# A change to a kernel

A Trainium2 kernel in raw Bass. Each change is traced through the code before it is run; then its result is given, and at the end why.

## The inputs

From the reference program:

~~~python
D_MODEL = 1024
BATCH = 1
SEQ = 256
DEPTH = 1
SSD_INNER = D_MODEL
SSD_HEAD_DIM = 64
SSD_HEADS = SSD_INNER // SSD_HEAD_DIM
SSD_GROUPS = 4
SSD_STATE = 128
SSD_CHUNK = 128
SSD_CONV = 4
SSD_BC = SSD_GROUPS * SSD_STATE
SSD_CONV_CH = SSD_INNER + 2 * SSD_BC
DT_MIN = 0.001
DT_MAX = 0.1
ATT_HEAD_DIM = 64
ATT_HEADS = D_MODEL // 128
ATT_INNER = ATT_HEADS * ATT_HEAD_DIM
Q_BLOCK = 128
N_GROUPS = 4
EXPERTS_PER_GROUP = 4
N_EXPERTS = N_GROUPS * EXPERTS_PER_GROUP
TOP_K = 2
EXPERT_FF = D_MODEL // 2
IN_SIZES = (SSD_INNER, SSD_CONV_CH, SSD_HEADS, ATT_INNER, ATT_INNER, ATT_INNER, ATT_HEADS, D_MODEL, D_MODEL)
N_IN = sum(IN_SIZES)
N_MOD = 6
DEEPNORM_ALPHA = (2 * DEPTH) ** 0.25
DEEPNORM_BETA = (8 * DEPTH) ** -0.25
LN_EPS = 1e-5
DEPTH_2 = 2
HEAD_DIM = 64
ROPE_THETA = 10000.0
NORM_EPS = 1e-6
QUERY_BLOCK = 128
N_MEM = 256
SWA_HEADS = 8
SWA_KV_HEADS = 2
SWA_WINDOW = 128
NSA_HEADS = 8
NSA_KV_GROUPS = 2
NSA_CMP_BLOCK = 32
NSA_CMP_STRIDE = 16
NSA_SEL_BLOCK = 64
def setup_inputs(seed=0):
    out = dict(first_inputs(seed))
    for name, value in second_inputs(seed + 1).items():
        if name != "x":
            out[name + "_2"] = value
    return out
def setup_inputs(seed=0):
    import zlib
    import numpy as np
    out = dict(_drawn_inputs(seed))
    spreads = {}
    factors = {'b_mod': 3.553,
     'conv_b': 5.441,
     'd_skip': 3.688,
     'ssd_norm_w': 4.55,
     'b_router_group': 6.046,
     'b_router_expert': 8.0,
     'swa_sinks_2': 3.651,
     'nsa_pe_k_2': 8.0,
     'mla_q_norm_2': 3.851,
     'norm_xattn_2': 3.464}
    for name, (base, spread) in spreads.items():
        noise = np.random.default_rng([zlib.crc32(name.encode()), seed]).standard_normal(out[name].shape)
        drawn = base * np.exp(spread * noise) if base else spread * noise
        out[name] = jnp.asarray(drawn.astype(out[name].dtype))
    for name, factor in factors.items():
        out[name] = (out[name] * factor).astype(out[name].dtype)
    return out
~~~

## The kernel

This version passes the check below. Parts that the changes do not touch are left out, as marked.

~~~python
import itertools
from contextlib import ExitStack
import numpy as np
import concourse.bass as bass
from concourse import mybir
F32 = mybir.dt.float32
F32R = mybir.dt.float32r
I32 = mybir.dt.int32
ALU = mybir.AluOpType
ACT = mybir.ActivationFunctionType
AX_X = mybir.AxisListType.X
P = 128
SEQ = 256
TB = SEQ // P
D = 1024
KD = D // P
# ... lines 17 to 22 left out
CONV_TILES = (D + 2 * SSD_GROUPS * SSD_N) // P
CONV_K = 4
# ... lines 25 to 28 left out
N_EXPERTS = N_GROUPS * PER_GROUP
FF = D // 2
KF = FF // P
GROUPED = 4
SLOT_TOKENS = P // 2
PAIRS = N_EXPERTS // 2
ROUNDS = SEQ // SLOT_TOKENS
PICKS = ROUNDS * N_EXPERTS + 2
ALPHA = float(2.0 ** 0.25)
LAYERS = 2
HEADS, HD = 8, 64
# ... lines 40 to 42 left out
MLA_Q, MLA_KV, MLA_QK, MLA_ROPE = 384, 256, 96, 32
XH, XD = 4, 128
# ... lines 45 to 52 left out
SLOTS = 3
SLOT = KD * HALF
G_MIX, G_XATTN, G_MEM, G_FFN, G_QN, G_KVN, G_PEK, G_PEV, G_END = (
    int(v) for v in np.cumsum([0, KD, KD, KD, KD, MLA_Q // P, MLA_KV // P, 16, 16]))
class Bank:
    def __init__(self, ap, full, free, given=0):
        self.ap, self.full, self.free, self.given = ap, full, free, given
        self.start, self.per, self.uses, self.total = {}, {}, {}, given
    def begin(self, part, per_round):
        self.part, self.start[part], self.per[part], self.uses[part] = part, self.total, per_round, {}
    def again(self):
        self.uses[self.part][0] = []
# ... lines 65 to 73 left out
    def nth(self, part, name, rnd=0):
        return self.start[part] + rnd * self.per[part] + self.uses[part][rnd if part == "layer" else 0].index(name) + 1
class Steps:
    def __init__(self, eng, sem):
        self.eng, self.sem, self.base, self.n, self.rnd, self.per = eng, sem, 0, 0, 0, 0
    def begin(self, rnd, per):
        self.n, self.rnd, self.per = 0, rnd, per
    def done(self, ins):
        ins.then_inc(self.sem, 1)
        self.n += 1
    def settle(self):
        self.eng.wait_ge(self.sem, self.base + self.rnd * self.per + self.n)
# ... lines 86 to 91 left out
        self.sem, self.parts, self.start, total = sem, {}, {}, 0
        for part, (rounds, names) in parts.items():
# ... lines 94 to 96 left out
    def at(self, part, name, rnd=0):
# ... lines 98 to 101 left out
MOD_CHUNKS = [f"mod{i}" for i in range(6 * D // HALF)]
# ... lines 103 to 107 left out
PAIR_CHUNKS = ["gate0", "gate1", "up0", "up1", "down0", "down1"]
# ... lines 109 to 126 left out
    done = sum(GATE_PARTS_AT[:n])
# ... lines 128 to 155 left out
    place, at, landed = {}, 0, [0] * SLOTS
    for part, (rounds, names) in PARTS.items():
# ... lines 158 to 168 left out
PLACE = place_chunks()
# ... lines 170 to 174 left out
def two_blocks(nc, t, out):
    with ExitStack() as ctx, nc.allow_non_contiguous_dma(reason="small vectors turned onto partitions"):
        def sb(name, shape, dt=F32):
            return ctx.enter_context(nc.sbuf_tensor(name, shape, dt))
        def sem(name):
            return ctx.enter_context(nc.semaphore(name))
# ... lines 181 to 183 left out
        h_rows_at = -(-nc.sbuf_base // 32) * 32
        h_rows = sb("h_rows", [P, TB, D])
        h_t_at = -(-nc.sbuf_base // 32) * 32
        h_t = sb("h_t", [P, KD, SEQ])
# ... lines 188 to 213 left out
        rt_s = sb("rt_s", [P, 24, TB, PER_GROUP])
        rt_m = sb("rt_m", [P, TB, N_EXPERTS])
# ... lines 216 to 222 stand in the diff
        var_in = sb("var_in", [P, TB])
        rstd = sb("rstd", [P, TB])
# ... lines 225 to 241 left out
        arena = sb("arena", [P, ARENA])
# ... lines 243 to 245 left out
        h_t_r = nc.alloc_sbuf_tensor_at("h_t_r", [P, KD, SEQ], F32R, offset=h_t_at)
        def view(at, *shape):
            n = int(np.prod(shape))
            assert at + n <= ARENA, (at, shape)
            v = arena[:, at:at + n]
            if len(shape) == 2:
                v = v.rearrange("p (a b) -> p a b", b=shape[1])
            elif len(shape) == 3:
                v = v.rearrange("p (a b c) -> p a b c", b=shape[1], c=shape[2])
            return v
        GATES_AT = 12 * D + CONV_TILES * (SEQ + CONV_K - 1) + TB * D
        at = 0
# ... lines 258 to 261 left out
        conv = view(at, CONV_TILES, SEQ)
        ssd_y = view(at + CONV_TILES * SEQ, TB, D)
# ... lines 264 to 278 stand in the diff
        alpha_ident = view(at + 5 * D + 192, 1, P)
        at += 6 * D
# ... lines 281 to 312 left out
        at = 0
# ... lines 314 to 352 left out
        at = S_AT + 3072
# ... lines 354 to 360 left out
        def view_r(name, at, *shape):
            return nc.alloc_sbuf_tensor_at(name, [P, *shape], F32R, offset=arena_at + at * 4)
        early_places = view_r("early_w0", QT_AT + SLOT, SLOT), view_r("early_w1", QT_AT, SLOT)
        late_places = view_r("late_w0", 0, SLOT), view_r("late_w1", LAT_AT, SLOT)
        early_small = view_r("early_w2", QT_AT - 2816, SLOT // 2)
        high_w = {name: late_places[(i + 1) % 2] for i, name in enumerate(SPLIT)}
        high_w["gu1"] = view_r("gu_w", 2 * PW + KD * SEQ, SLOT)
# ... lines 368 to 371 left out
                                                                  (fourth, second), ("in5", first), ("g0", second))})
# ... lines 373 to 379 stand in the diff
        in_proj = nc.alloc_sbuf_tensor_at("gate_w1", [P, TB, PW], F32R, offset=arena_at)
        in_gates = nc.alloc_sbuf_tensor_at("gate_w0", [P, TB, 3 * D], F32R, offset=arena_at + TB * PW * 4)
        gate_high_w = [in_gates[:, :, 5 * HALF:], in_proj[:, :, 0:HALF], in_proj[:, :, C_BQ:C_BQ + HALF], view_r("gate_w3", QT_AT - 2816 + 1024, TB, HALF)[:, :, :]]
        ROT_AT, KT_AT = QT_AT - 2816, QT_AT + 2048
        o_low = {"a": view_r("oa_low", LAT_AT - 1024, KF, SEQ), "b": view_r("ob_low", SLOT, KF, SEQ), "c": view_r("oc_low", ROT_AT, KF, SEQ)}
        o_high = {"a": view_r("oa_high", ROT_AT + 1024, KF, SEQ), "b": view_r("ob_high", KT_AT, KF, SEQ), "c": view_r("oc_high", KT_AT + 1024, KF, SEQ)}
        o_low["x"], o_high["x"] = o_low["a"], o_high["a"]
        mg_high, mem_high, hf_high = (view_r(name, v, KD, SEQ) for name, v in (("mg_high", ROT_AT), ("mem_high", KT_AT + 3072), ("hf_high", QT_AT)))
# ... lines 388 to 396 left out
        G, BANKS = (G0, G1), {"G0": G0, "G1": G1, "S": S, "P": PT, "O": O, "X": X}
# ... lines 398 to 429 left out
        M0, M1, MO, MX = (Bank(b.ap, sem(f"expert_{n}_full"), sem(f"expert_{n}_free"), given)
# ... lines 431 to 455 left out
        odd_up_landed = sem("odd_landed_up0")
# ... lines 457 to 462 stand in the diff
        x_ready = Named(sem("x_ready"), mid=(1, ["x0", "x1"]), layer=(LAYERS, ["ffn0", "ffn1"]))
# ... lines 464 to 466 left out
        squares = Named(sem("squares"), first=(1, ["gy0", "gy1"]), layer=(LAYERS, norms), last=(1, ["out0", "out1"]))
        var_ready = Named(sem("var_ready"), first=(1, ["h", "gy0", "gy1", "ln1_0", "h2_0", "ln1_1", "h2_1"]), mid=(1, ["ln2"]), layer=(LAYERS, norms), last=(1, ["out0", "out1"]))
        rstd_ready = Named(sem("rstd_ready"), first=(1, ["h", "gy0", "gy1", "ln1_0", "h2_0", "ln1_1", "h2_1"]), mid=(1, ["ln2"]), layer=(LAYERS, norms), last=(1, ["out0", "out1"]))
# ... lines 470 to 481 left out
        def chunk(eng, part, name, rnd=0):
            slot, count, per = PLACE[part, name]
            eng.wait_ge(landed[slot], count + rnd * per)
# ... lines 485 to 489 left out
        def gate_number(name, q, rnd):
# ... lines 491 to 496 stand in the diff
            def claim(b, name, rnd=0):
                v = b.turn(name, rnd)
                if not (isinstance(v, int) and v == 0):
                    pe.wait_ge(b.free, v)
# ... lines 501 to 565 left out
            def score_step(part, step, q, kk, rnd=0):
# ... lines 567 to 570 left out
                for i in range(heads_of(step)) if kind in ("mla", "x") else (0, 2, 1, 3):
                    half, pr = divmod(i, 2)
                    if kind in ("mla", "x"):
                        head, lo, n = heads_of(step) * pp + i, 0, MLA_QK if kind == "mla" else XD
                        ins = pe.matmul(s4[:, i, 0:nk], q[0:n, head, qb * P:(qb + 1) * P], kk[0:n, head, 0:nk], start=True, stop=True)
                        continue
                    lo, pair = HD * half, 2 * pp + pr
# ... lines 578 to 635 left out
            def mod_strips(i):
# ... lines 637 to 643 left out
                for k in range(KD):
                    lanes = slice(32 * (k % 4), 32 * (k % 4) + 32)
# ... lines 646 to 850 left out
            pe.matmul(X.ap[:, 16:32], upto, picked[:, 1, :], start=False, stop=True)
            pe.matmul(X.ap[:, 32:48], ones, picked[:, 0, :], start=True, stop=False)
# ... lines 853 to 868 stand in the diff
                    for tb, b in enumerate((S, PT)):
                        for i, part in enumerate((pair_high, pair_low)):
# ... lines 871 to 873 left out
                            ins.then_inc(b.full if half else half_joined, 1)
# ... lines 875 to 881 stand in the diff
                b.end(1)
# ... lines 883 to 898 stand in the diff
                for kind, b in enumerate((M0, M1)):
# ... lines 900 to 909 stand in the diff
                claim(M0, "hid", q)
                for k in range(KF):
                    ins = pe.transpose(M0.ap[:, k * P:(k + 1) * P], expert_t[:, 0, k * P:(k + 1) * P], ident[:, :])
                ins.then_inc(M0.full, 1)
                claim(M1, "turned", q)
                pe.wait_ge(pick_g_ready, q + 1)
                for tb in range(TB):
                    pe.transpose(M1.ap[:, tb * P:(tb + 1) * P], pick_g[:, tb, :], ident[:, :])
# ... lines 918 to 930 stand in the diff
                                            start=k == 0, stop=k == KF - 1)
                    ins.then_inc(y.full, 1)
            even_w = [[keys(pair_w[e], KD, HALF)[:, k, :] for k in range(KD)] for e in range(2)]
# ... lines 934 to 948 stand in the diff
            def gain_columns(l):
# ... lines 950 to 964 left out
            for l in range(LAYERS):
# ... lines 966 to 1244 left out
                def down(k, tb, half, w, c):
# ... lines 1246 to 1271 left out
        def _(sync):
            last = [None] * SLOTS
            def sources(part, name, rnd):
                def cols(w, lo, n):
# ... lines 1276 to 1297 left out
                w, lo, n = {"qb": ("mla_w_q_b_2", 0, HEADS * MLA_QK), "kvb": ("mla_w_kv_b_2", 0, D), "bra": ("w_br_a_2", 0, D),
# ... lines 1299 to 1302 left out
            def load(part, name, rnd=0):
                slot, before = PLACE[part, name][0], last[PLACE[part, name][0]]
                if before:
                    where, use = used[before[0], before[1]]
                    if isinstance(where, Bank):
                        sync.wait_ge(where.full, where.nth(before[0], use, before[2]))
                    else:
                        sync.wait_ge(where, use(before[2]))
# ... lines 1311 to 1323 left out
            def load_expert(name, p):
# ... lines 1325 to 1327 left out
                sync.dma_start(keys(pair_w[j], w.shape[1], w.shape[2]), w).then_inc(expert_landed[j], 16)
            for name in FIRST_CHUNKS:
# ... lines 1330 to 1341 left out
                if name in ("mod6", "mod7"):
                    j = ("mod6", "mod7").index(name)
                    sync.wait_ge(mod_parts, MOD_SUMMED.index(MOD_LATE[j]) + 1)
                    load_expert(f"down{j}", 0)
            for j, name in enumerate(PAIR_CHUNKS[:SLOTS]):
                part, use, rnd = last[j]
                where, what = used[part, use]
                if isinstance(where, Bank):
                    sync.wait_ge(where.full, where.nth(part, what, rnd))
                else:
                    sync.wait_ge(where, what(rnd))
# ... lines 1353 to 1359 stand in the diff
                    for e in range(2):
                        load_expert(f"gate{e}", p)
                    return
                w = [t["w_gate"][0, 2 * p + e].rearrange("(k p s) n -> p k (s n)", p=P, s=GROUPED) for e in range(2)]
                sync.dma_start(odd_w[0].rearrange("p (k s) n -> p k (s n)", s=GROUPED), w[0]).then_inc(odd_landed[0], 16)
                for half, dst in enumerate(odd_w[1]):
                    sync.dma_start(dst.rearrange("p s n -> p (s n)"), w[1][:, half, :]).then_inc(odd_landed[1], 16)
            def load_up(p, after):
# ... lines 1368 to 1372 left out
                for half, dst in enumerate(odd_up):
                    sync.dma_start(dst[:, :, :].rearrange("p t n -> p (t n)"), w[:, half, :]).then_inc(odd_up_landed, 16)
            def up_done(q):
                return M1.full, M1.nth("moe", "up", q)
# ... lines 1377 to 1383 stand in the diff
            load_gates(1, 1, (rows.sem, rows.at("first", "h2_1")))
            load_up(1, (X.full, X.nth("first", "places")))
# ... lines 1386 to 1388 left out
            for p in range(1, PAIRS):
# ... lines 1390 to 1405 left out
            for s in range(SLOTS):
                where, count = done_with[PAIR_CHUNKS[s]]
                used["moe", f"slot{s}"] = (where, lambda rnd, count=count: count(n_rounds * PAIRS - 1))
                last[s] = ("moe", f"slot{s}", 0)
            for rnd in range(LAYERS):
                for name in [f"in{i}" for i in IN_ORDERS[rnd][rnd:]] + LAYER_CHUNKS[6:]:
# ... lines 1412 to 1414 left out
                    if name == "in1" and rnd == 0:
                        sync.wait_ge(*up_done(n_rounds * PAIRS - 1))
                        for i, row in enumerate(("ln2_g", "ln2_b")):
                            sync.dma_start(ln_rows[:, 2 + i, :], t[row].broadcast_to([P, D])).then_inc(in_ln, 16)
            for tb in range(TB):
                sync.wait_ge(out_ready, tb + 1)
                sync.dma_start(out[0, tb * P:(tb + 1) * P, :], h_rows[:, tb, :]).then_inc(stored, 16)
            sync.wait_ge(stored, 16 * TB)
        @block.gpsimd
        def _(pool):
# ... lines 1425 to 1476 left out
            for tb in range(TB):
                pool.wait_ge(var_ready.sem, var_ready.at("last", f"out{tb}"))
                pool.tensor_tensor(rstd[:, tb:tb + 1], var_in[:, tb:tb + 1], half_power[:, tb:tb + 1], ALU.pow).then_inc(rstd_ready.sem, 1)
        @block.scalar
        def _(act):
# ... lines 1482 to 1494 left out
            def copy_turned(part, tag, n, dst, rnd=0, size=P):
                for r in range(n):
# ... lines 1497 to 1499 left out
                    act.activation(d, b.ap[0:size, 0:d.shape[1] * SEQ].rearrange("p (k n) -> p k n", n=SEQ), ACT.Copy).then_inc(b.free, 1)
            def take(part, name, dst, func=ACT.Copy, scale=1.0, rnd=0, only=range(2)):
                for i in only:
# ... lines 1503 to 1510 left out
                    act.activation(d, src, func, scale=scale if isinstance(scale, float) else scale[:, i:i + 1]).then_inc(b.free, 1)
# ... lines 1512 to 1514 left out
            def make_high(name, rnd, *free, part="layer"):
                slot, count, per = PLACE[part, name]
                act.wait_ge(landed[slot], count + rnd * per)
                for where, value in free:
                    act.wait_ge(where, value)
                n = chunk_size(name)
                act.activation(high_of(name, rnd)[:, 0:n], ring[:, slot, 0:n], ACT.Copy).then_inc(high_ready.sem, 1)
# ... lines 1522 to 1557 left out
            def keep_strips(i):
                b = mod_bank(i)
                act.wait_ge(b.full, b.nth("first", f"{MOD_CHUNKS[i]}s"))
                act.activation(mod_cols(i), b.ap[:, 0:HALF], ACT.Copy).then_inc(b.free, 1)
            def make_first_high(half):
                slot, count, _ = PLACE["first", "xbc0"]
                part = slice(half * SLOT // 2, (half + 1) * SLOT // 2)
                act.wait_ge(landed[slot], count)
                act.activation(high_of("xbc0", 0)[:, part], ring[:, slot, part], ACT.Copy).then_inc(high_ready.sem, 1)
# ... lines 1567 to 1622 left out
            act.activation(b_rows[:, :, :], O.ap[:, :].rearrange("p (g n) -> p g n", n=SSD_N), ACT.Copy).then_inc(O.free, 1)
# ... lines 1624 to 1628 left out
            act.activation(states[:, :, :], S.ap[:, :].rearrange("p (g n) -> p g n", n=SSD_R * SSD_P), ACT.Copy).then_inc(S.free, 1)
# ... lines 1630 to 1646 left out
            for i in (6, 7):
                b = mod_bank(i)
                act.wait_ge(b.full, b.nth("first", MOD_CHUNKS[i]))
# ... lines 1650 to 1655 stand in the diff
            act.activation(rt_s[:, 12, :, 1:2], rt_s[:, 12, :, 0:1], ACT.Exp).then_inc(route_out, 1)
            def layer_vectors(l):
                for lo, name, n in ((G_MIX, "norm_mix_2", KD), (G_XATTN, "norm_xattn_2", KD), (G_MEM, "norm_mem_2", KD), (G_FFN, "norm_ffn_2", KD),
                                    (G_QN, "mla_q_norm_2", 3), (G_KVN, "mla_kv_norm_2", 2)):
                    act.dma_start(stage[lo:lo + n, :], t[name][l].rearrange("(t p) -> t p", p=P)).then_inc(in_layer, 16)
                for lo, name in ((G_PEK, "nsa_pe_k_2"), (G_PEV, "nsa_pe_v_2")):
                    act.dma_start(stage[lo:lo + 16, :], t[name][l].rearrange("(j a) d -> j (a d)", a=2)).then_inc(in_layer, 16)
                act.dma_start(sink_neg[:, :], t["swa_sinks_2"][l].rearrange("(a n) -> a n", a=1).broadcast_to([P, HEADS])).then_inc(in_layer, 16)
# ... lines 1664 to 1677 stand in the diff
                for e in range(2):
                    lanes = slice(e * SLOT_TOKENS, (e + 1) * SLOT_TOKENS)
# ... lines 1680 to 1690 stand in the diff
                    return b.full, b.nth("layer", tag, l)
                if l == 0:
# ... lines 1693 to 1706 left out
                def make_first_gate_high(free):
                    slot, count, per = PLACE["layer", "g0"]
                    act.wait_ge(landed[slot], count + l * per)
                    act.wait_ge(*free)
                    for half in range(2):
                        part = slice(half * SLOT // 2, (half + 1) * SLOT // 2)
                        act.activation(high_of("g0", l)[:, part], ring[:, slot, part], ACT.Copy).then_inc(high_ready.sem, 1)
# ... lines 1714 to 1735 left out
                def make_gate_high(name, q):
                    slot, count, per = PLACE["layer", name]
                    act.wait_ge(landed[slot], count + l * per)
# ... lines 1739 to 1744 left out
                    act.activation(gate_high_w[q], gate_piece(name, q, ring), ACT.Copy).then_inc(gate_high, 1)
# ... lines 1746 to 1748 left out
                for i in range(2):
                    for tb, b in enumerate(G):
# ... lines 1751 to 1754 left out
                        act.activation(new_v[:, tb, i * SEQ:(i + 1) * SEQ].rearrange("p (h d) -> p h d", d=HD), kv[:, :, HD:], ACT.Copy).then_inc(b.free, 1)
# ... lines 1756 to 1776 left out
                for n, step in enumerate(MIXER_STEPS):
# ... lines 1778 to 1780 left out
                    if step[0] == "cmp":
                        act.activation(probs_t[:, 0, 0, :], PT.ap[:, 0:P], ACT.Copy).then_inc(PT.free, 1)
# ... lines 1783 to 1842 left out
                act.activation(root_row[:, 0, :], X.ap[:, 0:SEQ], ACT.Copy).then_inc(X.free, 1)
                def hidden_high(c):
                    act.wait_ge(G1.free, G1.nth("layer", f"gu{c}", l))
                    act.activation(ff_high[:, 2 * c:2 * c + 2, :], ff_t[:, 2 * c:2 * c + 2, :], ACT.Copy).then_inc(ff_high_ready, 1)
# ... lines 1847 to 1864 left out
        def _(dve):
# ... lines 1866 to 1999 left out
            def add_modulation(i, ks=range(KD)):
                if i in MOD_LATE:
                    place, arrived, count = pair_w[4 + i - 10], late_landed[i - 10], 16
                else:
                    slot, count, _ = PLACE["first", MOD_CHUNKS[i]]
# ... lines 2005 to 2066 left out
            for g in range(4):
                lanes = slice(32 * g, 32 * g + 24)
# ... lines 2069 to 2218 left out
            for i in range(TB * SSD_GROUPS):
# ... lines 2220 to 2222 left out
                dve.tensor_tensor(decay[:, i], b.ap[:, :].rearrange("p (r n) -> p r n", n=P),
                                  over(dt_a[:, 2, c, g * SSD_R:(g + 1) * SSD_R], P), ALU.subtract).then_inc(b.free, 1)
# ... lines 2225 to 2267 left out
            for tb in range(TB):
                for i, b in enumerate(G):
                    cols = half_of(i)
                    dve.wait_ge(b.full, b.nth("first", f"so{i}b{tb}"))
                    dve.scalar_tensor_tensor(gate_ssd[:, tb, cols], gate_ssd[:, tb, cols], 1.0, b.ap[:, :], ALU.add, ALU.mult).then_inc(b.free, 1)
# ... lines 2273 to 2286 left out
            def joined(tb, i):
                b, cols = G[i], half_of(i)
                dve.wait_ge(b.full, b.nth("first", f"o{i}b{tb}"))
                dve.scalar_tensor_tensor(resid[:, tb, cols], b.ap[:, :], 0.5, mod[:, 2, cols], ALU.mult, ALU.mult).then_inc(b.free, 1)
                dve.wait_ge(b.free, b.nth("first", f"o{i}b{tb}"))
            def summed(tb, i):
                cols = half_of(i)
# ... lines 2294 to 2311 left out
            def shifted(tb):
                dve.scalar_tensor_tensor(h_rows[:, tb, :], h_rows[:, tb, :], rstd[:, tb:tb + 1], mod[:, 3, :], ALU.mult, ALU.add).then_inc(rows.sem, 1)
# ... lines 2314 to 2353 left out
            def do(ins):
                st.done(ins)
                st.settle()
# ... lines 2357 to 2363 left out
            dve.tensor_tensor(small(0), rt[:, :, 0:N_GROUPS], over(one(2), N_GROUPS), ALU.subtract).then_inc(route_in, 1)
# ... lines 2365 to 2374 left out
            dve.tensor_tensor(one(12), one(11), one(10), ALU.subtract).then_inc(route_in, 1)
# ... lines 2376 to 2384 left out
            do(dve.tensor_tensor(place[:, :, 0:N_EXPERTS], X.ap[:, 0:32].rearrange("p (t e) -> p t e", t=TB), picked[:, :, :], ALU.mult))
            dve.sem_inc(X.free, 1)
            def pick_slots(q, dst, gate):
                for j in range(2):
                    for tb in range(TB):
                        c = bass.ds(q * 2 + j, 1)
                        d = dst[:, tb, j * SLOT_TOKENS:(j + 1) * SLOT_TOKENS]
                        ins = dve.tensor_scalar(d, slot_row[:, 0, :], place[:, tb, c], None, ALU.is_equal)
# ... lines 2393 to 2399 stand in the diff
                dve.sem_inc(m.full, m.given)
                dve.sem_inc(m.free, m.given)
            for i in range(1, ROUNDS):
                st.done(dve.tensor_scalar(place[:, :, i * N_EXPERTS:(i + 1) * N_EXPERTS], place[:, :, 0:N_EXPERTS],
                                          -float(i * SLOT_TOKENS), None, ALU.add))
            do(dve.tensor_reduce(rounds_f[:, 0:1], load_of[:, 0, :], AX_X, ALU.max))
# ... lines 2406 to 2413 stand in the diff
            do(dve.tensor_scalar(one(16), rt_s[:, 12, :, 1], 1.0, None, ALU.add))
            do(dve.tensor_tensor(one(16), one(16), one(3), ALU.mult))
            do(dve.reciprocal(one(16), one(16)))
            do(dve.tensor_scalar(one(16), one(16), 0.5, None, ALU.mult))
            do(dve.tensor_tensor(one(17), one(16), rt_s[:, 12, :, 1], ALU.mult))
            do(dve.tensor_tensor(small(18), small(13), over(one(16), PER_GROUP), ALU.mult))
            do(dve.tensor_tensor(small(19), small(15), over(one(17), PER_GROUP), ALU.mult))
# ... lines 2421 to 2425 left out
            for part in (pair_high, pair_low):
                st.done(dve.tensor_scalar(part.rearrange("p (k n) -> p k n", n=P), across(ident[:, :], KD), 0.0, None, ALU.mult))
            st.done(dve.memset(place[:, :, PICKS - 2:], 0.0))
            st.done(dve.memset(gate_of[:, :, PICKS - 2:], 0.0))
            st.settle()
            for i in range(ROUNDS):
# ... lines 2432 to 2443 stand in the diff
                dve.wait_ge(M1.full, M1.nth("moe", "up", q))
                dve.tensor_tensor(by_pair(expert_t[:, 0, :]), in_pairs(expert_t[:, 1, :]), in_pairs(M1.ap[:, :]), ALU.mult).then_inc(M1.free, 1)
# ... lines 2446 to 2459 stand in the diff
            for half in range(2):
# ... lines 2461 to 2472 left out
            def gained(half):
                cols = slice(half * HALF, (half + 1) * HALF)
# ... lines 2475 to 2480 left out
            def scaled(half):
                cols = slice(half * HALF, (half + 1) * HALF)
# ... lines 2483 to 2502 left out
            for l in range(LAYERS):
# ... lines 2504 to 2549 left out
                for half, name in enumerate(("g0a", "g0")):
                    slot, part = PLACE["layer", "g0"][0], slice(half * SLOT // 2, (half + 1) * SLOT // 2)
                    dve.wait_ge(high_ready.sem, high_ready.at("layer", name, l))
                    dve.tensor_tensor(ring_r[:, slot, part], ring[:, slot, part], high_of("g0", l)[:, part].bitcast(F32), ALU.subtract).then_inc(low_ready.sem, 1)
# ... lines 2554 to 2558 left out
                def make_gate_low(name, q):
                    dve.wait_ge(gate_high, gate_number(name, q, l))
                    dve.tensor_tensor(gate_piece(name, q, ring_r), gate_piece(name, q, ring), gate_high_w[q].bitcast(F32), ALU.subtract).then_inc(gate_low, 1)
# ... lines 2562 to 2581 left out
                def make_blocks():
# ... lines 2583 to 2585 left out
                    for v in range(2):
                        for half in range(2):
                            lanes = slice(HD * half, HD * half + HD)
# ... lines 2589 to 2608 left out
                def mask_blocks(n, step):
# ... lines 2610 to 2623 left out
                    dve.tensor_tensor(s8, s8, over(neg_max[:, n % 2, :], CMP), ALU.subtract).then_inc(masked.sem, 1)
# ... lines 2625 to 2796 left out
                dve.wait_ge(squares.sem, squares.at("last", f"out{tb}"))
                dve.tensor_scalar(var_in[:, tb:tb + 1], square_sum[:, tb:tb + 1], 1.0 / D, RMS_EPS, ALU.mult, ALU.add).then_inc(var_ready.sem, 1)
            def out_rows(tb):
                dve.wait_ge(rstd_ready.sem, rstd_ready.at("last", f"out{tb}"))
# ... lines 2801 to 2838 left out
~~~

## The check

Each version is built for the chip and then run in the instruction-level simulator with its race detector on. The run must end, and the outputs must be finite and agree with the reference within bounds. A version can fail by a data race, a semaphore race, a deadlock, NaN or inf, wrong values, a read of memory that it has not written, or a refusal by the build. The simulator fills memory that was never written with NaN and refuses most reads of bytes that still belong to an earlier tile.

## Change 1, to the kernel above

~~~diff
--- before.py
+++ after.py
@@ -216,7 +216,7 @@
         back = sb("back", [P, PER_GROUP])
         gates = sb("gates", [P, TB, N_EXPERTS])
         rounds_f = sb("rounds_f", [P, 4])
-        rounds_i = sb("rounds_i", [1, 2], I32)
+        rounds_i = sb("rounds_i", [1, 3], I32)
         bn = sb("bn", [P, TB, 2, 6])
         mean_var = sb("mean_var", [P, TB, 2])
         square_sum = sb("square_sum", [P, TB])
@@ -264,15 +264,14 @@
         pair_w = [ring[:, j, :] if j < SLOTS else arena[:, GATES_AT + (j - SLOTS) * SLOT:GATES_AT + (j - SLOTS + 1) * SLOT] for j in range(len(PAIR_CHUNKS))]
         odd_w = arena[:, 0:SLOT].rearrange("p (k n) -> p k n", n=HALF), [arena[:, lo:lo + SLOT // 2].rearrange("p (k n) -> p k n", n=HALF) for lo in (12 * D, GATES_AT - 2 * D)]
         odd_up = x_rows, arena[:, 14 * D:16 * D].rearrange("p (t n) -> p t n", n=D)
-        pick = view(at, TB, P)
-        pick_g = view(at + SEQ, TB, P)
+        pick_g = view(at + 3 * SEQ, TB, P)
         gate_pair, gate_slot = view(at + 5 * D + 320, TB, 2), view(at + 5 * D + 324, 1, 1)
-        taken_t = view(at + D, KD, P)
+        taken_t = view(at + D, KD // 2, SEQ), h_t[:, KD // 2:, :]
         pair_y = view(at + 2 * D, 1, D)
         expert_t = view(at + 3 * D, 2, HALF)
         hid_t = view(at + 4 * D, KF, P)
         place = view(at + 4 * D + 512, TB, PICKS)
-        gate_of = view(at + 4 * D + 768, TB, PICKS)
+        gate_of = view(at + 4 * D + 512 + TB * PICKS, TB, PICKS)
         slot_row = view(at + 5 * D, 1, SLOT_TOKENS)
         picked = view(at + 5 * D + 64, TB, N_EXPERTS)
         load_of = view(at + 5 * D + 128, 1, N_EXPERTS)
@@ -373,7 +372,17 @@
         first_places = view_r("first_w0", S_AT - 2048, SLOT), view_r("first_w1", 0, SLOT)
         high_w.update({name: first_places[i % 2] for i, name in enumerate(FIRST_SPLIT)})
         pick_t = view_r("pick_t", 6 * D + 2 * SEQ, 1, SEQ)
-        pair_high, pair_low = h_t_r[:, 0:KF, :].rearrange("p k n -> p (k n)"), h_t_r[:, KF:KD, :].rearrange("p k n -> p (k n)")
+        pick_r = view_r("pick_r", 6 * D, TB, 2 * P)
+        pair_high, pair_low = h_t_r[:, 0:KF, :].rearrange("p k n -> p (k n)"), view_r("pair_low", 8 * D, D)
+        routed_low = nc.alloc_sbuf_tensor_at("routed_low", [P, TB, D], F32R, offset=h_rows_at)
+        routed_high = [view_r(f"routed_high{i}", v, n * P) for i, (v, n) in enumerate(((4 * D, 8), (11 * D - P, 1), (11 * D + 3 * P, 5), (GATES_AT + 3 * SLOT, 2)))]
+        ROUTED_PIECES = [(0, 0, 8), (1, 0, 1), (1, 1, 5), (1, 6, 2)]
+        def routed(part, tb, k):
+            if part:
+                return routed_low[:, tb, k * P:(k + 1) * P]
+            for piece, (at_tb, lo, n) in zip(routed_high, ROUTED_PIECES):
+                if tb == at_tb and lo <= k < lo + n:
+                    return piece[:, (k - lo) * P:(k - lo + 1) * P]
         tri_r = view_r("tri_r", 12 * D + 12 * SEQ, SEQ)
         first_high = view_r("first_high", 6 * D + CONV_TILES * SEQ, KD, SEQ)
         mix_high, mix_low = first_low, h_t_r
@@ -457,6 +466,7 @@
         odd_landed = [sem(f"odd_landed_gate{e}") for e in range(2)]
         expert_landed = [sem(f"expert_landed_{name}") for name in PAIR_CHUNKS]
         pick_ready, pick_g_ready = sem("pick_ready"), sem("pick_g_ready")
+        routed_high_ready, routed_low_ready = sem("routed_high_ready"), sem("routed_low_ready")
         expert_tanhed = sem("expert_tanhed")
         z_tanhed = sem("z_tanhed")
         norms = ["mix", "qn", "kvn", "mem", "xattn", "ffn"]
@@ -491,6 +501,10 @@
             return len(GATE_PARTS) * rnd + GATE_PARTS.index((name, q)) + 1
         def keys(w, k, n):
             return w[:, 0:k * n].rearrange("p (k n) -> p k n", n=n)
+        def out_count(b, q, odd, last=False):
+            if not odd:
+                return b.nth("moe", "out_even", q)
+            return b.nth("moe", "taken0" if last else "out_odd", q - 1)
         block = ctx.enter_context(nc.Block())
         @block.tensor
         def _(pe):
@@ -853,16 +867,28 @@
             pe.matmul(X.ap[:, 32:48], ones, picked[:, 1, :], start=False, stop=True)
             pe.matmul(X.ap[:, 48:48 + SLOT_TOKENS], ones, tri[:, 0:SLOT_TOKENS], start=True, stop=True).then_inc(X.full, 1)
             end()
-            def gather(q, name="taken"):
-                pe.wait_ge(pick_ready, q + 1)
+            def first_gather(p):
+                pe.wait_ge(pick_ready, p + 1)
                 for j, b in enumerate((MO, MX)):
-                    claim(b, name, q - 1)
+                    claim(b, f"taken{p}")
                     for i in range(4):
                         k = 4 * j + i
                         for tb in range(TB):
-                            ins = pe.matmul(b.ap[:, i * P:(i + 1) * P], h_rows[:, tb, k * P:(k + 1) * P], pick[:, tb, :],
+                            ins = pe.matmul(b.ap[:, i * P:(i + 1) * P], h_rows[:, tb, k * P:(k + 1) * P], pick_r[:, tb, p * P:(p + 1) * P].bitcast(F32),
                                             start=tb == 0, stop=tb == TB - 1)
                     ins.then_inc(b.full, 1)
+            def gather_two(q):
+                pe.wait_ge(routed_low_ready, len(ROUTED_PIECES))
+                pe.wait_ge(pick_ready, q + 4)
+                for r in range(2):
+                    for j, b in enumerate((MO, MX)):
+                        claim(b, f"taken{r}", q)
+                        for i in range(2):
+                            for tb in range(TB):
+                                for part in range(2):
+                                    ins = pe.matmul(b.ap[:, i * SEQ:(i + 1) * SEQ], routed(part, tb, 4 * r + 2 * j + i), pick_r[:, tb, :],
+                                                    start=tb == 0 and part == 0, stop=tb == TB - 1 and part == 1)
+                        ins.then_inc(b.full, 1)
             def scatter(q, stop=False):
                 for half in range(2):
                     pe.wait_ge(pair_low_ready, q * 2 + half + 1)
@@ -875,7 +901,8 @@
             begin("mid")
             for b in EXPERT_BANKS:
                 b.begin("start", 0)
-            gather(0, "taken")
+            for p in range(2):
+                first_gather(p)
             pe.wait_ge(rounds_ready, 1)
             n_pairs = pe.value_load(rounds_i[0:1, 1:2], min_val=PAIRS, max_val=PAIRS * ROUNDS)
             for b in EXPERT_BANKS:
@@ -883,16 +910,19 @@
             for b, n in ((M0, 2), (M1, 2), (MO, 2), (MX, 2)):
                 b.begin("moe", n)
             for b in (MO, MX):
-                pe.wait_ge(b.free, b.nth("start", "taken"))
-            def expert_pair(q, gate_landed, gate_w, up_landed, up_w):
+                pe.wait_ge(b.free, b.nth("start", "taken1"))
+            last_even = pe.value_load(rounds_i[0:1, 2:3], min_val=PAIRS - 2, max_val=PAIRS * ROUNDS - 2)
+            def expert_pair(q, odd, gate_landed, gate_w, up_landed, up_w, last=False):
                 def weights_of(e, kind):
                     if kind == 0:
                         pe.wait_ge(*gate_landed[e])
                         return gate_w[e]
                     pe.wait_ge(*up_landed[e])
                     return up_w[e]
-                for b in (MO, MX):
-                    pe.wait_ge(b.free, q * 2 + 1)
+                two = q - odd
+                if not odd:
+                    for b in (MO, MX):
+                        pe.wait_ge(b.free, two * 2 + 2)
                 claim(M0, "gate", q)
                 claim(M1, "up", q)
                 halves = [slice(e * SLOT_TOKENS, (e + 1) * SLOT_TOKENS) for e in range(2)]
@@ -900,10 +930,11 @@
                     both_w = [weights_of(e, kind) for e in range(2)]
                     for k in range(KD):
                         for lanes, w in zip(halves, both_w):
-                            ins = pe.matmul(b.ap[lanes, :], taken_t[:, k, lanes], w[k], start=k == 0, stop=k == KD - 1)
+                            slots = slice(odd * P + lanes.start, odd * P + lanes.stop)
+                            ins = pe.matmul(b.ap[lanes, :], taken_t[k // 4][:, k % 4, slots], w[k], start=k == 0, stop=k == KD - 1)
                     ins.then_inc(b.full, 1)
                 for y in (MO, MX):
-                    pe.wait_ge(y.free, q * 2 + 2)
+                    pe.wait_ge(y.free, two * 2 + 3 + odd)
                 pe.wait_ge(M1.free, q * 2 + M1.given)
                 scatter(q)
                 pe.wait_ge(M1.free, M1.nth("moe", "up", q))
@@ -918,13 +949,15 @@
                 for tb in range(TB):
                     ins = pe.matmul(M1.ap[:, SEQ:SEQ + 2], pick_g[:, tb, :], gate_pair[:, tb, :], start=tb == 0, stop=tb == TB - 1)
                 ins.then_inc(M1.full, 1)
-                gather(q + 1)
+                if odd and not last:
+                    gather_two(two)
                 pe.wait_ge(M0.free, M0.nth("moe", "hid", q))
                 for e in range(2):
                     pe.wait_ge(expert_landed[4 + e], q * 16 + 16)
                 both_d = [keys(pair_w[4 + e], KF, D) for e in range(2)]
                 for half, y in enumerate((MO, MX)):
-                    claim(y, "out", q)
+                    if not last:
+                        claim(y, ("out_even", "out_odd")[odd], two)
                     for k in range(KF):
                         for lanes, wd in zip(halves, both_d):
                             ins = pe.matmul(y.ap[lanes, :], hid_t[:, k, lanes], wd[:, k, half * HALF:(half + 1) * HALF],
@@ -934,15 +967,20 @@
             odd_gate_w = [[odd_w[0][:, k, :] for k in range(KD)], [odd_w[1][k // 4][:, k % 4, :] for k in range(KD)]]
             even_up_w = [[keys(pair_w[2 + e], KD, HALF)[:, k, :] for k in range(KD)] for e in range(2)]
             odd_up_w = [[odd_up[k // 4].rearrange("p t (k n) -> p (t k) n", n=HALF)[:, k % 4, :] for k in range(KD)], even_up_w[1]]
-            with pe.Fori(0, n_pairs, 2) as q:
-                expert_pair(q, [(expert_landed[e], q * 8 + 16) for e in range(2)], even_w,
-                            [(expert_landed[2], q * 8 + 16), (expert_landed[3], q * 16 + 16)], even_up_w)
-                for b in (M0, M1, MO, MX):
+            def even_and_odd(q, last=False):
+                expert_pair(q, 0, [(expert_landed[e], q * 8 + 16) for e in range(2)], even_w,
+                            [(expert_landed[2], q * 8 + 16), (expert_landed[3], q * 16 + 16)], even_up_w, last)
+                for b in (M0, M1):
                     b.again()
-                expert_pair(q + 1, [(odd_landed[e], (q * 8 + 16) * (e + 1)) for e in range(2)], odd_gate_w,
-                            [(odd_up_landed, q * 16 + 32), (expert_landed[3], q * 16 + 32)], odd_up_w)
+                expert_pair(q + 1, 1, [(odd_landed[e], (q * 8 + 16) * (e + 1)) for e in range(2)], odd_gate_w,
+                            [(odd_up_landed, q * 16 + 32), (expert_landed[3], q * 16 + 32)], odd_up_w, last)
+            with pe.Fori(0, last_even, 2) as q:
+                even_and_odd(q)
+            for b in (M0, M1):
+                b.again()
+            even_and_odd(last_even, last=True)
             for y in (MO, MX):
-                pe.wait_ge(y.free, n_pairs * 2 + 2)
+                pe.wait_ge(y.free, n_pairs * 2 + 1)
             pe.wait_ge(M1.free, n_pairs * 2 + M1.given)
             scatter(n_pairs, stop=True)
             end()
@@ -1353,7 +1391,7 @@
                 load_expert(name, 0)
             done_with = {**{f"gate{e}": (M0.full, lambda q: M0.nth("moe", "gate", q)) for e in range(2)},
                          **{f"up{e}": (M1.full, lambda q: M1.nth("moe", "up", q)) for e in range(2)},
-                         **{f"down{e}": (MX.full, lambda q: MX.nth("moe", "out", q)) for e in range(2)}}
+                         **{f"down{e}": (MX.full, lambda q, odd: out_count(MX, q, odd)) for e in range(2)}}
             def load_gates(p, q, after):
                 sync.wait_ge(*after)
                 if p % 2 == 0:
@@ -1377,7 +1415,7 @@
             def load_rest(p, q, names=PAIR_CHUNKS[3:]):
                 for name in names:
                     where, count = done_with[name]
-                    sync.wait_ge(where, count(q - 1))
+                    sync.wait_ge(where, count(q - 1, (p - 1) % 2) if name.startswith("down") else count(q - 1))
                     load_expert(name, p)
             def gate_done(q):
                 return M0.full, M0.nth("moe", "gate", q)
@@ -1650,6 +1688,8 @@
                 act.activation(by_group(mod_cols(i)), in_groups(b.ap[:, :]), ACT.Copy).then_inc(b.free, 1)
             for tb in range(TB):
                 copy_block("h2", tb, h_t)
+            for piece, (tb, lo, n) in zip(routed_high, ROUTED_PIECES):
+                act.activation(piece[:, :], h_rows[:, tb, lo * P:(lo + n) * P], ACT.Copy).then_inc(routed_high_ready, 1)
             act.wait_ge(route_in, 1)
             act.activation(rt_s[:, 1], rt_s[:, 0], ACT.Exp).then_inc(route_out, 1)
             act.wait_ge(route_in, 2)
@@ -1664,14 +1704,18 @@
                 act.dma_start(w2[:, 0, :], t["nsa_wk2_2"][l]).then_inc(in_layer, 16)
                 act.dma_start(w2[:, 1, :], t["nsa_wv2_2"][l]).then_inc(in_layer, 16)
             layer_vectors(0)
-            def take_tokens(at_q):
+            for p in range(2):
                 for j, b in enumerate((MO, MX)):
-                    act.wait_ge(b.full, at_q)
-                    act.activation(taken_t[:, 4 * j:4 * j + 4, :], b.ap[:, :].rearrange("p (k n) -> p k n", n=P), ACT.Copy).then_inc(b.free, 1)
-            take_tokens(MO.nth("start", "taken"))
+                    act.wait_ge(b.full, b.nth("start", f"taken{p}"))
+                    act.activation(taken_t[j][:, :, p * P:(p + 1) * P], b.ap[:, :].rearrange("p (k n) -> p k n", n=P), ACT.Copy).then_inc(b.free, 1)
+            def take_two(q):
+                for r in range(2):
+                    for j, b in enumerate((MO, MX)):
+                        act.wait_ge(b.full, b.nth("moe", f"taken{r}", q))
+                        act.activation(taken_t[r][:, 2 * j:2 * j + 2, :], b.ap[:, :].rearrange("p (k n) -> p k n", n=SEQ), ACT.Copy).then_inc(b.free, 1)
             act.wait_ge(rounds_ready, 1)
-            n_pairs = act.value_load(rounds_i[0:1, 1:2], min_val=PAIRS, max_val=PAIRS * ROUNDS)
-            with act.Fori(0, n_pairs) as q:
+            last_even = act.value_load(rounds_i[0:1, 2:3], min_val=PAIRS - 2, max_val=PAIRS * ROUNDS - 2)
+            def pair_scalars(q, odd, last=False):
                 act.wait_ge(M0.full, M0.nth("moe", "gate", q))
                 act.activation(expert_t[:, 0, :], M0.ap[:, :], ACT.Tanh, scale=0.5).then_inc(expert_tanhed, 1)
                 act.wait_ge(M1.full, M1.nth("moe", "turned", q))
@@ -1680,11 +1724,17 @@
                     ins = act.activation(gate_slot[lanes, 0, :], M1.ap[lanes, SEQ + e:SEQ + e + 1], ACT.Copy)
                 ins.then_inc(gate_slot_ready, 1)
                 act.activation(pick_t[:, 0, :], M1.ap[:, 0:SEQ], ACT.Copy).then_inc(M1.free, 1)
-                take_tokens(MO.nth("moe", "taken", q))
+                if odd and not last:
+                    take_two(q - 1)
                 for half, b in enumerate((MO, MX)):
                     cols = slice(half * HALF, (half + 1) * HALF)
-                    act.wait_ge(b.free, b.nth("moe", "out", q))
+                    act.wait_ge(b.free, out_count(b, q, odd, last))
                     act.activation(pair_high[:, cols], pair_y[:, 0, cols], ACT.Copy).then_inc(pair_high_ready, 1)
+            with act.Fori(0, last_even, 2) as q:
+                for odd in range(2):
+                    pair_scalars(q + odd, odd)
+            for odd in range(2):
+                pair_scalars(last_even + odd, odd, last=True)
             for l in range(LAYERS):
                 def done(tag):
                     b = banks_of("layer", tag)[1]
@@ -2393,7 +2443,8 @@
                         if gate:
                             ins = dve.tensor_copy(gate_pair[:, tb, j:j + 1], gate_of[:, tb, c])
                 return ins
-            pick_slots(0, pick, False).then_inc(pick_ready, 1)
+            for p in range(2):
+                pick_slots(p, pick_r[:, :, p * P:(p + 1) * P], False).then_inc(pick_ready, 1)
             for i, b, m in zip(MOD_LATE, G, (M0, M1)):
                 take_modulation(i)
                 dve.wait_ge(b.free, b.nth("first", MOD_CHUNKS[i]))
@@ -2406,8 +2457,10 @@
             do(dve.tensor_scalar(rounds_f[:, 1:2], rounds_f[:, 0:1], float(SLOT_TOKENS) + 0.5, 1.0, ALU.is_ge, ALU.add))
             for i in range(2, ROUNDS):
                 do(dve.scalar_tensor_tensor(rounds_f[:, 1:2], rounds_f[:, 0:1], float(i * SLOT_TOKENS) + 0.5, rounds_f[:, 1:2], ALU.is_ge, ALU.add))
-            do(dve.tensor_scalar(rounds_f[:, 2:3], rounds_f[:, 1:2], float(PAIRS), None, ALU.mult))
-            do(dve.tensor_copy(rounds_i[:, :], rounds_f[0:1, 1:3]))
+            for i in range(2):
+                st.done(dve.tensor_scalar(rounds_f[:, 2 + i:3 + i], rounds_f[:, 1:2], float(PAIRS), -2.0 * i, ALU.mult, ALU.add))
+            st.settle()
+            do(dve.tensor_copy(rounds_i[:, :], rounds_f[0:1, 1:4]))
             dve.sem_inc(rounds_ready, 1)
             dve.wait_ge(route_out, 2)
             do(dve.tensor_reduce(one(3), small(1), AX_X, ALU.add))
@@ -2432,12 +2485,18 @@
                 st.done(dve.tensor_copy(gate_of[:, :, i * N_EXPERTS:(i + 1) * N_EXPERTS], gates[:, :, :]))
             st.settle()
             dve.sem_inc(pair_low_ready, 2)
-            n_pairs = dve.value_load(rounds_i[0:1, 1:2], min_val=PAIRS, max_val=PAIRS * ROUNDS)
+            last_even = dve.value_load(rounds_i[0:1, 2:3], min_val=PAIRS - 2, max_val=PAIRS * ROUNDS - 2)
             pick_slots(0, pick_g, True).then_inc(pick_g_ready, 1)
-            dve.wait_ge(MX.full, MX.nth("start", "taken"))
-            with dve.Fori(0, n_pairs) as q:
-                dve.wait_ge(MX.full, q * 2 + 1)
-                pick_slots(q + 1, pick, False).then_inc(pick_ready, 1)
+            dve.wait_ge(MX.full, MX.nth("start", "taken1"))
+            dve.wait_ge(routed_high_ready, len(ROUTED_PIECES))
+            for piece, (tb, lo, n) in zip(routed_high, ROUTED_PIECES):
+                cols = slice(lo * P, (lo + n) * P)
+                dve.tensor_tensor(routed_low[:, tb, cols], h_rows[:, tb, cols], piece[:, :].bitcast(F32), ALU.subtract).then_inc(routed_low_ready, 1)
+            def pair_vectors(q, odd, last=False):
+                if not odd and not last:
+                    dve.wait_ge(MX.full, q * 2 + 2)
+                    for p in range(2):
+                        pick_slots(q + 2 + p, pick_r[:, :, p * P:(p + 1) * P], False).then_inc(pick_ready, 1)
                 dve.wait_ge(expert_tanhed, q + 1)
                 dve.scalar_tensor_tensor(expert_t[:, 1, :], expert_t[:, 0, :], 1.0, M0.ap[:, :], ALU.add, ALU.mult).then_inc(M0.free, 1)
                 dve.wait_ge(M0.free, M0.nth("moe", "gate", q))
@@ -2446,14 +2505,20 @@
                 dve.wait_ge(M0.full, M0.nth("moe", "hid", q))
                 dve.tensor_copy(hid_t[:, :, :], M0.ap[:, :].rearrange("p (k n) -> p k n", n=P)).then_inc(M0.free, 1)
                 dve.wait_ge(M1.full, M1.nth("moe", "turned", q))
-                pick_slots(q + 1, pick_g, True).then_inc(pick_g_ready, 1)
+                if not (odd and last):
+                    pick_slots(q + 1, pick_g, True).then_inc(pick_g_ready, 1)
                 for half, b in enumerate((MO, MX)):
                     cols = slice(half * HALF, (half + 1) * HALF)
                     dve.wait_ge(gate_slot_ready, q + 1)
-                    dve.wait_ge(b.full, b.nth("moe", "out", q))
+                    dve.wait_ge(b.full, out_count(b, q, odd, last))
                     dve.scalar_tensor_tensor(pair_y[:, 0, cols], b.ap[:, :], gate_slot[:, 0, :], mod[:, 5, cols], ALU.mult, ALU.mult).then_inc(b.free, 1)
                     dve.wait_ge(pair_high_ready, q * 2 + half + 1)
                     dve.tensor_tensor(pair_low[:, cols], pair_y[:, 0, cols], pair_high[:, cols].bitcast(F32), ALU.subtract).then_inc(pair_low_ready, 1)
+            with dve.Fori(0, last_even, 2) as q:
+                for odd in range(2):
+                    pair_vectors(q + odd, odd)
+            for odd in range(2):
+                pair_vectors(last_even + odd, odd, last=True)
             dve.sem_inc(last_used, 1)
             def mix_low_half(l, half):
                 turned_low("mix", (half + 1) * KD // 2, mix_low, mix_high, l, g_col[:, G_MIX:], half * KD // 2)
~~~

### Trace

**1. Hunks in order.**
- `rounds_i` grows to [1,3].
- Arena views, with `at` = 6·D = 6144 (inferred from `pick_t` at `6*D+2*SEQ`): `pick` is removed, `pick_g` moves to 6912, `taken_t` becomes (arena 7168..8192, `h_t[:, 4:8]`), `gate_of` moves.
- New F32R aliases: `pick_r` 6144..6656, `pair_low` 8192..9216, `routed_low` over `h_rows`, four `routed_high` pieces.
- Two new semaphores; `out_count`.
- PE: `first_gather`, `gather_two`, paired loop up to `last_even`, peeled last two pairs, new MO/MX waits.
- SP: down waits through `out_count`.
- ACT: four high copies, `take_two`, `pair_scalars`.
- DVE: two picks at a time, `last_even` computed, low subtraction, `pair_vectors`.

**2. Layout, in floats.**
PICKS = 4·16+2 = 66.
- `pick_r` 6144..6656, `pick_t` 6656..6912, `pick_g` 6912..7168, `taken_t[0]` 7168..8192: contiguous and disjoint.
- `pair_y = view(at + 2 * D, 1, D)` = 8192..9216. `expert_t` 9216..10240, `hid_t` 10240..10752.
- `place` 10752..10884, `gate_of` 10884..11016.
- `routed_high[1]` 11136..11264 ends where `slot_row` starts (11264).
- `alpha_ident` 11456..11584, `gate_pair` 11584..11588, `gate_slot` 11588.
- `routed_high[2]` 11648..12288 ends where `odd_w[1]` starts.
- `routed_high[0]` 4096..5120 lies above `odd_w[0]` (SLOT = 8·512 = 4096).
- `routed_high[3]` follows the last `pair_w`.

The MoE views do not collide, with one exception: `pair_low = view_r("pair_low", 8 * D, D)` is 8192..9216, exactly `pair_y`. Some earlier tenants of the `routed_high` bytes are in left-out lines.

**3. MO/MX counts.**
Start uses: taken0 = 1, taken1 = 2, so `start["moe"]` = 2 with per = 2. The use order is out_even, taken0, taken1, out_odd, so `nth` = 2+2q+{1,2,3,4} with q even.
- q=0: out_even 3, taken0 4, taken1 5, out_odd 6.
- q=2: 7, 8, 9, 10.
- Even entry waits for free ≥ 2q+2: 2, then 6. At q=2 this covers `take_two` (free 4, 5) and the odd output (6).
- Peeled pairs, L = n−2: out_even is 2L+3; odd is `nth("taken0", L)` = 2L+4 = 2n. No gather runs in between, so this is the real increment count.

The full counts agree across PE, ACT and DVE.

**4. Wait before `scatter`.**
`pe.wait_ge(y.free, two * 2 + 3 + odd)`: for q=0 this is 3; for q=1 it is 4. By step 3, free is 2 after the start takes, and 3 would come only after DVE drains out_even of q=0, which follows this wait on PE. Is this a deadlock?

The passing code decides it. There, start "taken" = 1, per = 2, order taken, out, and the wait was `q * 2 + 2` = 2 at q=0, with ACT having given free = 1. The old final wait was `n_pairs * 2 + 2`, while uses total 1+2n. So one extra free increment per trip offset exists beyond the uses: `dve.sem_inc(m.free, m.given)` is printed only for `zip(MOD_LATE, G, (M0, M1))`, and `given` for MO/MX is in left-out lines.

If MO had given = g, `nth("start","taken")` = g+1, and DVE's old `wait_ge(MX.full, q * 2 + 1)` for the pick overwrite implies g = 0. With g = 0, the old q=0 wait for free ≥ 2 needs the second use to be freed before `scatter(0)`. The old second use is `gather(1)`, which comes after that wait, and that would contradict the passing run.

**5. Correction of steps 3 and 4.**
The passing code therefore has an offset g = 1 in free, with the start take as number 2:
- Old `q*2+2` at q=0 is the start take; at q=1 it is 4, out(0) (taken 3, out 4). This fits: the banks are drained before `scatter`.
- Old final `2n+2` is out(n−1) = 2+2(n−1)+2. This fits.
- Old entry wait `q*2+1` at q=1 is 3, taken(0). This fits. DVE's `MX.full ≥ q*2+1` at q=1 is 3, the gather just done. This fits.

New numbering with g = 1: start taken0 2, taken1 3; out_even 2q+4, taken0 2q+5, taken1 2q+6, out_odd 2q+7.
- Scatter wait: even 2q+3 = out_odd(q−2), or taken1 at the start. Odd 2q+4 = out_even. Both are reachable and correct.
- Entry wait 2q+2 = taken1(q−2), after `take_two`. Correct.
- DVE `MX.full ≥ q*2+2` = taken1(q−2), so `gather_two` has finished reading `pick_r`. At q=0, the preceding wait on taken1 = 3 covers it.
- Final: last odd = taken0(L) = 2L+5 = 2n+1, which matches `n_pairs * 2 + 1`.

The deadlock suspicion is closed by these numbers.

**6. Peeled pairs without `claim`.**
The even output overwrites MO after free ≥ 2L+3, which is the previous odd output. The odd one follows free ≥ 2L+4, which is out_even. Both banks are drained first.

**7. `pick_ready` and `taken_t`.**
The start gives 1, 2. Trip q adds picks q+2 and q+3, giving q+4, which `gather_two` awaits. The highest pick column is 2(n−1)+1 ≤ 63 per 32 pairs, below 66. `take_two` overwrites `taken_t` after MO.full taken0, a matmul issued after the odd pair's gate and up matmuls. The Trainium skill, "TensorE: Matmul & The Clock Gate", states that matmuls complete in program order, so those reads are over.

**8. `pair_low` over `pair_y`.**
DVE writes `pair_y` of pair q, ACT copies it to `pair_high`, and DVE subtracts in place after `pair_high_ready`. PE reads `pair_low` in `scatter(q+1)`. The next `pair_y` write waits on `b.full` out(q+1), whose matmuls follow `scatter(q+1)`, so that reuse is ordered. The initial zeroing is settled before `pair_low_ready`. The DVE write-then-read on `pair_y` passes through ACT's wait on `b.free`. The aliasing is ordered throughout.

**9. `routed_high` and `routed_low`.**
- ACT's copies read `h_rows` after `copy_block("h2", tb, h_t)`, whose PSUM waits follow PE's turning of those rows.
- DVE's in-place subtraction waits on `MX.full` taken1 (both first gathers have read `h_rows`) and `routed_high_ready` ≥ 4, the full count.
- `gather_two` waits `routed_low_ready` ≥ 4.
- `routed()` covers tb0 k 0..7, and tb1 k 0, 1..5, 6..7.
- Each 256-column group closes before the next `start` in its bank.
- `h_rows` now holds only low parts. Whether later code reads the h2 rows is in left-out lines; the printed residual is `resid`.

**10. New neighbours on DVE and ACT.**
- The two `rounds_f` writes are followed by `st.settle()` before the copy. They give 8r and 8r−2, within the `value_load` bounds.
- ACT writes `h_t[:, 4:]` after MO/MX full, which are matmuls after the router's reads of `h_t`.
- The dropped last `pick_g` has no waiter: PE's highest wait is n.

**11. SP.**
`count(q-1, (p-1)%2)`: p=1 gives out_even(0); p=2 gives out_odd(0), never a peeled count, since q−1 ≤ n−2. The final loop over `PAIR_CHUNKS[:3]` uses only the one-argument gate and up lambdas. Whether left-out lines call the down lambda is not shown.

**12. Forecast.**
No printed line gives a certain fault. The riskiest new access is the in-place overwrite of `h_rows` by `routed_low`, closed by `dve.wait_ge(MX.full, MX.nth("start", "taken1"))` and `dve.wait_ge(routed_high_ready, len(ROUTED_PIECES))`. The remaining risk is a race with earlier tenants of the `routed_high` bytes. A pass is expected.

Verdict before the run: it passes the check (chance of passing: 62 in 100).

### Result

The version passed the check. It also gave the right result on a Trainium2 chip.

## Why change 1 passed

A near version read memory that it had not written, or went out of bounds:

~~~text
RuntimeError: Attempt to read data for sbuf tensor arena (id: 62) accessed memory that's potentially conflicting with
  - pick_r_62 (line 362, 
~~~

From that version to this one:

~~~diff
--- before.py
+++ after.py
@@ -265,5 +265,4 @@
         odd_w = arena[:, 0:SLOT].rearrange("p (k n) -> p k n", n=HALF), [arena[:, lo:lo + SLOT // 2].rearrange("p (k n) -> p k n", n=HALF) for lo in (12 * D, GATES_AT - 2 * D)]
         odd_up = x_rows, arena[:, 14 * D:16 * D].rearrange("p (t n) -> p t n", n=D)
-        pick = view(at, TB, 2 * P)
         pick_g = view(at + 3 * SEQ, TB, P)
         gate_pair, gate_slot = view(at + 5 * D + 320, TB, 2), view(at + 5 * D + 324, 1, 1)
@@ -876,5 +875,5 @@
                         k = 4 * j + i
                         for tb in range(TB):
-                            ins = pe.matmul(b.ap[:, i * P:(i + 1) * P], h_rows[:, tb, k * P:(k + 1) * P], pick[:, tb, p * P:(p + 1) * P],
+                            ins = pe.matmul(b.ap[:, i * P:(i + 1) * P], h_rows[:, tb, k * P:(k + 1) * P], pick_r[:, tb, p * P:(p + 1) * P].bitcast(F32),
                                             start=tb == 0, stop=tb == TB - 1)
                     ins.then_inc(b.full, 1)
~~~

The weakest place is the selection matrix. DVE now writes it only as `pick_r`, in `pick_slots(p, pick_r[:, :, p * P:(p + 1) * P], False)`. `pick_r` is a separate F32R tensor placed over arena floats 6144..6656. `gather_two` reads it as F32R, while `first_gather` pairs it with the fp32 `h_rows`.

The rule comes from the check and the message. The simulator refuses most reads under one tensor of bytes last written under another. The passing line keeps the writer's tensor and changes only the dtype: `pick_r[:, tb, p * P:(p + 1) * P].bitcast(F32)`.

The near version read `pick = view(at, TB, 2 * P)`, a slice of `arena`, over bytes of `pick_r`, as the message shows. The message names that pair: a read of `arena` conflicting with `pick_r_62`. It names no instruction; the `first_gather` matmul is the reader, being the only read that differs from the version that passed. `pick_ready` ordered that read in both versions, so the fault is the name, not the timing. That version on a chip: not run.

The other aliases respect the rule. `h_rows` is read by `first_gather` before `routed_low` overwrites it, held by `dve.wait_ge(MX.full, MX.nth("start", "taken1"))`. `pair_y` is rewritten under its own name before each read that follows a `pair_low` write.

The trace in hindsight. Step 5 decided it. No step checked under which name `first_gather` reads the picks, which is where the near version failed.

- Step 3: "taken0 = 1, taken1 = 2" is false; the values are 2 and 3, and q=0 gives 4, 5, 6, 7. Its other counts are one too low as well: q=2 gives 8, 9, 10, 11, and the peeled pairs 2L+4 and 2L+5. The entry wait of 6 at q=2 covers `take_two` but not the odd output, which is 7.
- Step 4: "implies g = 0" is false; g = 1, as step 5 corrected, so the old start take is 2, not 1.
- Step 11: "never a peeled count" is false; q−1 = n−2 is the peeled even pair, count 2L+4, harmless because `out_count` ignores `last` there.

Steps 2 (`at`, `HALF`), 5 (`given`), 9 (`copy_block`) and 11 rested on left-out lines. The pass settles the doubts on earlier `routed_high` tenants, later `h_rows` reads and the down lambda.

To carry over. When a change makes a buffer's writer use an `alloc_sbuf_tensor_at` alias, list every reader of what that writer wrote, until the bytes are rewritten under another name, and check that each reads through that alias, with `bitcast` where another dtype is needed, rather than through a view of the tensor underneath.
